# A change to a kernel

A Trainium2 kernel in Tile. Each change is traced through the code before it is run; then its result is given, and at the end why.

## The inputs

From the reference program:

~~~python
D_MODEL = 1024
BATCH = 1
SEQ = 4096
DEPTH = 1
N_META = 16
LRU_WIDTH = 1024
LRU_HEADS = 8
LRU_BLOCK = LRU_WIDTH // LRU_HEADS
CONV_WIDTH = 4
LRU_C = 8.0
RET_HEADS = 8
RET_QK_DIM = 64
RET_V_DIM = 128
RET_QK_WIDTH = RET_HEADS * RET_QK_DIM
RET_WIDTH = RET_HEADS * RET_V_DIM
CHUNK = 128
ROPE_BASE = 10000.0
MIX_WIDTH = LRU_WIDTH + RET_WIDTH
SPLIT_SIZES = (LRU_WIDTH, LRU_WIDTH, RET_QK_WIDTH, RET_QK_WIDTH, RET_WIDTH, RET_WIDTH)
IN_WIDTH = sum(SPLIT_SIZES)
EPS = 1e-6
kernel_name = 'hymba_style_rglru_retention_hybrid'
_first_inputs = setup_inputs
_narrow_inputs = setup_inputs
~~~

The reference program's inputs, by name, type and shape:

~~~text
x: float32 [1, 4096, 1024]
meta_tokens: float32 [16, 1024]
norm_gain: float32 [1, 1024]
w_in: float32 [1, 1024, 5120]
conv_w: float32 [1, 4, 1024]
conv_b: float32 [1, 1024]
w_rg: float32 [1, 8, 128, 128]
b_rg: float32 [1, 1024]
w_ig: float32 [1, 8, 128, 128]
b_ig: float32 [1, 1024]
lru_lambda: float32 [1, 1024]
ret_norm_gain: float32 [1, 1024]
w_out: float32 [1, 2048, 1024]
final_norm_gain: float32 [1024]
~~~

## The kernel

This version passes the check below. Parts that the changes do not touch are left out, as marked.

~~~python
import math
from contextlib import ExitStack
import numpy as np
import concourse.bass as bass
import concourse.tile as tile
from concourse import mybir
from concourse._compat import with_exitstack
F32 = mybir.dt.float32
F32R = mybir.dt.float32r
AF = mybir.ActivationFunctionType
ALU = mybir.AluOpType
PSUM = bass.MemoryType.PSUM
DRAM = bass.MemoryType.DRAM
P = 128
D = 1024
KT = D // P
SEQ = 4096
NM = 16
NT = SEQ // P
HEADS = 8
QK = 64
VD = 128
EPS = 1e-6
LW = 1024
TB = 512
NBIG = 28
@with_exitstack
def hybrid_kernel(ctx: ExitStack, tc: tile.TileContext, xa, xt, x, meta, w_in, w_out,
# ... lines 29 to 31 left out
    cpool = ctx.enter_context(tc.tile_pool(name="const", bufs=1))
    big = ctx.enter_context(tc.tile_pool(name="big", bufs=NBIG))
    raws = ctx.enter_context(tc.tile_pool(name="raws", bufs=6))
    dpool = ctx.enter_context(tc.tile_pool(name="dpool", bufs=1, space=DRAM))
    psp = ctx.enter_context(tc.tile_pool(name="psp", bufs=2, space=PSUM))
    acd = ctx.enter_context(ExitStack())
    mp = acd.enter_context(tc.tile_pool(name="mp", bufs=2))
    ydram = [dpool.tile([P, 16, P], F32, name=f"ydram{n}") for n in range(NT)]
    def const(shape, name, src=None, dtype=F32):
        t = cpool.tile(shape, dtype, name=name)
        if src is not None:
            nc.sync.dma_start(out=t, in_=src)
        return t
# ... lines 45 to 58 left out
    cm2 = const([P, 8], "cm2")
    def rsqrt_mean(dst, src, np_, cols, scale):
        nc.gpsimd.tensor_scalar(dst, src, scale, EPS, op0=ALU.mult, op1=ALU.add)
        nc.gpsimd.tensor_tensor(dst, dst, pm_half[:np_, :cols], op=ALU.pow)
    def channel_constants():
        nc.vector.tensor_scalar(hb, vec[:, 2:4, :], 0.5, None, op0=ALU.mult)
# ... lines 65 to 67 left out
        tmp = {}
        for nm in ("ee", "nabs", "z", "zp", "w", "w2", "acc", "ml", "sp"):
            tmp[nm] = const([P, 8], "lam_" + nm)
        ee, nabs, z, zp, w, w2, acc, ml, sp = tmp.values()
        nc.vector.memset(ee, math.e)
        nc.scalar.activation(nabs, lam, AF.Abs)
        nc.vector.tensor_scalar(nabs, nabs, -1.0, None, op0=ALU.mult)
        nc.gpsimd.tensor_tensor(z, ee, nabs, op=ALU.pow)
        nc.vector.tensor_scalar(zp, z, 2.0, None, op0=ALU.add)
        nc.vector.reciprocal(zp, zp)
        nc.vector.tensor_tensor(w, z, zp, op=ALU.mult)
        nc.vector.tensor_tensor(w2, w, w, op=ALU.mult)
        nc.vector.memset(acc, 1.0 / 19.0)
        for n in range(17, 0, -2):
            nc.vector.tensor_tensor(acc, acc, w2, op=ALU.mult)
            nc.vector.tensor_scalar(acc, acc, 1.0 / n, None, op0=ALU.add)
        nc.vector.tensor_tensor(acc, acc, w, op=ALU.mult)
        nc.vector.tensor_scalar(ml, lam, -1.0, 0.0, op0=ALU.mult, op1=ALU.max)
        nc.vector.scalar_tensor_tensor(sp, acc, 2.0, ml, op0=ALU.mult, op1=ALU.add)
        nc.vector.tensor_scalar(c4, sp, 2.0, None, op0=ALU.mult)
        nc.vector.tensor_scalar(cm2, sp, -4.0, None, op0=ALU.mult)
    def split(src, hi, lo, scale=None):
        if scale is None:
            nc.scalar.activation(hi, src, AF.Identity)
            nc.vector.tensor_tensor(lo, src, hi.bitcast(F32), op=ALU.subtract)
        else:
            nc.scalar.activation(hi, src, AF.Identity, scale=scale)
            nc.vector.scalar_tensor_tensor(lo, src, scale, hi.bitcast(F32),
                                           op0=ALU.mult, op1=ALU.subtract)
    def mm3(ps, a, b, start, stop):
        (ah, al), (bh, bl) = a, b
        nc.tensor.matmul(ps, ah, bh, start=start, stop=False)
        nc.tensor.matmul(ps, ah, bl, start=False, stop=False)
        nc.tensor.matmul(ps, al, bh, start=False, stop=stop)
    w_lru = w_in.rearrange("(k p) c -> p k c", p=P)
    idf = None
    def lru_weight(ph, b, kind, fast):
        c0 = kind * LW + (4 * ph + b) * P
        raw = raws.tile([P, KT, P], F32, tag="raw", name="lraw")
        nc.sync.dma_start(out=raw, in_=w_lru[:, :, c0:c0 + P])
        hi = big.tile([P, KT, P], F32R, tag="b", name="lwh")
        lo = big.tile([P, KT, P], F32R, tag="b", name="lwl")
        if fast:
            for k in range(KT):
                split(raw[:, k], hi[:, k], lo[:, k], scale=gain[:, k:k + 1])
        else:
            nc.gpsimd.tensor_tensor(raw, raw, gain.unsqueeze(2).to_broadcast([P, KT, P]), op=ALU.mult)
            split(raw, hi, lo)
        return hi, lo
    def gate_weight(ph):
        raw = raws.tile([P, 2, 4, P], F32, tag="raw", name="graw")
        nc.sync.dma_start(out=raw[:, 0], in_=w_rg[4 * ph:4 * ph + 4].rearrange("h i j -> i h j"))
        nc.sync.dma_start(out=raw[:, 1], in_=w_ig[4 * ph:4 * ph + 4].rearrange("h i j -> i h j"))
        hi = big.tile([P, 2, 4, P], F32R, tag="b", name="gwh")
        lo = big.tile([P, 2, 4, P], F32R, tag="b", name="gwl")
        split(raw, hi, lo)
        return hi, lo
    rws, rxs = {}, {}
    def ret_w(ph, kind, k2):
        if (ph, kind, k2) not in rws:
            raw = raws.tile([P, 2, 512], F32, tag="raw", name="cwraw")
            if kind == 0:
                for s in range(2):
                    c0 = 2048 + 512 * s + 256 * ph
                    nc.sync.dma_start(out=raw[:, :, s * 256:(s + 1) * 256],
                                      in_=w_lru[:, 2 * k2:2 * k2 + 2, c0:c0 + 256])
            else:
                c0 = 2048 + 1024 * kind + 512 * ph
                nc.sync.dma_start(out=raw, in_=w_lru[:, 2 * k2:2 * k2 + 2, c0:c0 + 512])
            hi = big.tile([P, 2, 512], F32R, tag="b", name="cwh")
            lo = big.tile([P, 2, 512], F32R, tag="b", name="cwl")
            for k in range(2):
                split(raw[:, k], hi[:, k], lo[:, k], scale=gain[:, 2 * k2 + k:2 * k2 + k + 1])
            rws[ph, kind, k2] = (hi, lo)
        return rws[ph, kind, k2]
    def ret_x(ph, n):
        if (ph, n) not in rxs:
            if n < 0:
                raw = raws.tile([P, KT, NM], F32, tag="raw", name="mraw")
                nc.sync.dma_start(out=raw, in_=xa[:, :, 0:NM])
                xm = big.tile([P, KT, P], F32R, tag="b", name="xm")
                nc.gpsimd.memset(xm.bitcast(F32), 0.0)
                split(raw, xm[:, :, 0:NM], xm[:, :, 32:32 + NM])
                rxs[ph, n] = xm
            else:
                raw = raws.tile([P, KT, P], F32, tag="raw", name="xraw")
                nc.sync.dma_start(out=raw, in_=xt[n])
                hi = big.tile([P, KT, P], F32R, tag="b", name="xhi")
                lo = big.tile([P, KT, P], F32R, tag="b", name="xlo")
                nc.scalar.activation(hi, raw, AF.Identity)
                nc.gpsimd.tensor_tensor(lo, raw, hi.bitcast(F32), op=ALU.subtract)
                rxs[ph, n] = (hi, lo)
        return rxs[ph, n]
    wst = [[[dpool.tile([P, 2, 512], F32, name=f"wst{h}_{i}_{g}") for g in range(2)] for i in range(8)]
           for h in range(2)]
    hdram = [dpool.tile([P, D], F32, name=f"hdram{n}") for n in range(NT)]
    def stage_w(h, k):
        r = []
        for kk in (k, k + 4):
            t = raws.tile([P, 2, 512], F32, tag="raw", name="sraw")
            r0 = (8 * h + kk) * P
            nc.sync.dma_start(out=t, in_=w_out[r0:r0 + P, :].rearrange("p (c d) -> p c d", c=2))
            nc.gpsimd.tensor_scalar(t, t, wsc[:, 8 * h + kk:8 * h + kk + 1], None, op0=ALU.mult)
            r.append(t)
        (b11, b12), (b21, b22) = [(t[:, 0], t[:, 1]) for t in r]
        def put(i, src):
            store.dma_start(out=wst[h][i][k // 2][:, k % 2, :], in_=src)
        put(1, b11)
        put(2, b21)
        put(3, b22)
        nc.gpsimd.tensor_tensor(b11, b12, b11, op=ALU.subtract)
        put(5, b11)
        nc.gpsimd.tensor_tensor(b12, b22, b12, op=ALU.subtract)
        put(7, b12)
        nc.gpsimd.tensor_tensor(b22, b22, b11, op=ALU.subtract)
        put(6, b22)
        nc.gpsimd.tensor_tensor(b21, b21, b22, op=ALU.subtract)
        put(4, b21)
    wo, ys = {}, {}
    xwp = None
    ORDER = ((1, 0), (6, 1), (7, 2), (5, 3), (2, 0), (4, 2), (3, 3))
    def out_w(h, i, g):
        if (h, i, g) not in wo:
            raw = raws.tile([P, 2, 512], F32, tag="raw", name="oraw")
            nc.sync.dma_start(out=raw, in_=wst[h][i][g])
            pool = xwp if i in (3, 4) or (i, g) == (2, 1) else big
            hi = pool.tile([P, 2, 512], F32R, tag="b", name="owh")
            lo = pool.tile([P, 2, 512], F32R, tag="b", name="owl")
            split(raw, hi, lo)
            wo[h, i, g] = (hi, lo)
        return wo[h, i, g]
    def out_y(h, n0, n1):
        raw = []
        for n in (n0, n1):
            t = raws.tile([P, 2, 4, P], F32, tag="raw", name="yraw")
            nc.sync.dma_start(out=t, in_=ydram[n][:, 8 * h:8 * h + 8, :].rearrange("p (g k) t -> p g k t", g=2))
            raw.append(t)
        (a11, a12), (a21, a22) = [(t[:, 0], t[:, 1]) for t in raw]
        y = {}
        def part(i, src):
            t = big.tile([P, 2, 4, P], F32R, tag="b", name="yop")
            split(src, t[:, 0], t[:, 1])
            y[i] = t
        s1 = osp.tile([P, 4, P], F32, name="s1")
        s2 = osp.tile([P, 4, P], F32, name="s2")
        part(1, a11)
        nc.vector.tensor_tensor(s1, a21, a22, op=ALU.add)
        nc.vector.tensor_tensor(s2, s1, a11, op=ALU.subtract)
        part(6, s2)
        nc.vector.tensor_tensor(a21, a11, a21, op=ALU.subtract)
        part(7, a21)
        part(5, s1)
        part(2, a12)
        part(4, a22)
        nc.vector.tensor_tensor(s2, a12, s2, op=ALU.subtract)
        part(3, s2)
        return y
    bounds = [0, NM + 2 * P] + [NM + 4 * P + TB * i for i in range(8)]
    ttiles = []
    for i in range(len(bounds) - 1):
        lo_, hi_ = bounds[i], bounds[i + 1]
        ttiles.append((lo_, hi_ - lo_, list(range(max(0, (lo_ - NM) // P), (hi_ - NM) // P))))
    rrow = [dpool.tile([1, TB], F32, name=f"rrow{i}") for i in range(len(ttiles))]
    with ExitStack() as ab:
        tp = ab.enter_context(tc.tile_pool(name="ab_t", bufs=1))
        def stats_tile(n):
            xn = raws.tile([P, D], F32, tag="raw", name="xn")
            if n < 0:
                nc.sync.dma_start(out=xn[:NM], in_=meta)
                nc.scalar.activation(xn[:NM], xn[:NM], AF.Square, accum_out=ssum[:NM, NT:NT + 1])
                rsqrt_mean(rstd[:NM, NT:NT + 1], ssum[:NM, NT:NT + 1], NM, 1, 1.0 / D)
                nc.gpsimd.tensor_copy(out=rstd[32:32 + NM, NT:NT + 1], in_=rstd[:NM, NT:NT + 1])
            else:
                nc.sync.dma_start(out=xn, in_=x[n * P:(n + 1) * P, :])
                nc.scalar.activation(xn, xn, AF.Square, accum_out=ssum[:, n:n + 1])
                rsqrt_mean(rstd[:, n:n + 1], ssum[:, n:n + 1], P, 1, 1.0 / D)
        def stats(i):
            t0, T, tiles = ttiles[i]
            if i == 0:
                stats_tile(-1)
            for n in tiles:
                stats_tile(n)
            if i > 0:
                store.dma_start(out=rrow[i][0, :T].rearrange("(n p) -> p n", p=P),
                                in_=rstd[:, tiles[0]:tiles[-1] + 1])
        def load_rb(ph, i):
            t0, T, tiles = ttiles[i]
            rb = mp.tile([P, TB], F32, tag="rb", name="rb", bufs=2)
            if ph == 0 and i == 0:
                pr = psp.tile([P, TB], F32, tag="c", name="pr")
                nc.tensor.matmul(pr[:, 0:NM], rstd[:NM, NT:NT + 1].to_broadcast([NM, P]), idf[:NM, :NM],
                                 start=True, stop=True)
                for j, n in enumerate(tiles):
                    nc.tensor.matmul(pr[:, NM + j * P:NM + (j + 1) * P],
                                     rstd[:, n:n + 1].to_broadcast([P, P]), idf, start=True, stop=True)
                nc.vector.tensor_copy(out=rb[:, :T], in_=pr[:, :T])
                store.dma_start(out=rrow[i][:, :T], in_=rb[0:1, :T])
            else:
                nc.sync.dma_start(out=rb[:, :T],
                                  in_=rrow[i][:, :T].partition_broadcast(P).rearrange("a b c -> a (b c)"))
            return rb
        def load_x(i, k2):
            t0, T, tiles = ttiles[i]
            raw = raws.tile([P, 2, TB], F32, tag="raw", name="xraw")
            nc.sync.dma_start(out=raw[:, :, :T], in_=xa[:, 2 * k2:2 * k2 + 2, t0:t0 + T])
            hi = big.tile([P, 2, TB], F32R, tag="b", name="xhi")
            lo = big.tile([P, 2, TB], F32R, tag="b", name="xlo")
            if i == 0 and k2 >= 2:
                nc.scalar.activation(hi[:, :, :T], raw[:, :, :T], AF.Identity)
                nc.gpsimd.tensor_tensor(lo[:, :, :T], raw[:, :, :T], hi[:, :, :T].bitcast(F32), op=ALU.subtract)
            else:
                split(raw[:, :, :T], hi[:, :, :T], lo[:, :, :T])
            return hi, lo
        def proj(ps, wt, parts, T):
            whi, wlo = wt
            for k in range(KT):
                hi, lo = parts[k // 2]
                mm3(ps[:, :T], (whi[:, k, :], wlo[:, k, :]), (hi[:, k % 2, :T], lo[:, k % 2, :T]),
                    k == 0, k == KT - 1)
        def block_front(ph, i, b, px, rb, T):
            ch = 4 * ph + b
            xl = mp.tile([P, 3 + TB], F32, tag="xlb", name="xlb", bufs=2)
            if i == 0:
                nc.vector.memset(xl[:, 0:3], 0.0)
            else:
                nc.vector.tensor_copy(out=xl[:, 0:3], in_=hist[:, b, :])
            nc.vector.tensor_tensor(xl[:, 3:3 + T], px[:, :T], rb[:, :T], op=ALU.mult)
            nc.vector.tensor_copy(out=hist[:, b, :], in_=xl[:, T:T + 3])
            xc = mp.tile([P, TB], F32, tag="xc", name="xc", bufs=2)
            head = nc.scalar.activation(xc[:, :T], xl[:, 3:3 + T], AF.Identity,
                                 bias=vec[:, 1, ch:ch + 1], scale=vec[:, 9, ch:ch + 1])
            for j in range(3):
                conv = nc.vector.scalar_tensor_tensor(xc[:, :T], xl[:, j:j + T], vec[:, 6 + j, ch:ch + 1],
                                               xc[:, :T], op0=ALU.mult, op1=ALU.add)
            xch = mp.tile([P, TB], F32R, tag="xch", name="xch", bufs=2)
            xcl = mp.tile([P, TB], F32R, tag="xcl", name="xcl", bufs=2)
            split(xc[:, :T], xch[:, :T], xcl[:, :T])
            return xc, xch, xcl, conv, head
        def block_back(ph, gw, st, T):
            b, xc, xch, xcl, pg, rb = st
            ch = 4 * ph + b
            ps = []
            for g in range(2):
                pgt = psp.tile([P, TB], F32, tag="cd"[g], name="pgt")
                mm3(pgt[:, :T], (gw[0][:, g, b, :], gw[1][:, g, b, :]), (xch[:, :T], xcl[:, :T]), True, True)
                ps.append(pgt)
            sg = tp.tile([P, TB], F32, tag="sg", name="sg", bufs=5)
            tg = mp.tile([P, TB], F32, tag="tg", name="tg", bufs=1)
            nc.vector.tensor_tensor(sg[:, :T], pg[:, :T], rb[:, :T], op=ALU.mult)
            nc.scalar.activation(tg[:, :T], sg[:, :T], AF.Tanh, scale=0.5)
            nc.vector.scalar_tensor_tensor(sg[:, :T], tg[:, :T], 1.0, sg[:, :T], op0=ALU.add, op1=ALU.mult)
            a = tp.tile([P, TB], F32, tag="a", name="a", bufs=4)
            t = tp.tile([P, TB], F32, tag="t", name="t", bufs=4)
            m = tp.tile([P, TB], F32, tag="m", name="m", bufs=4)
            nc.scalar.activation(a[:, :T], ps[0][:, :T], AF.Tanh, bias=hb[:, 0, ch:ch + 1], scale=0.5)
            nc.scalar.activation(m[:, :T], ps[1][:, :T], AF.Tanh, bias=hb[:, 1, ch:ch + 1], scale=0.5)
            nc.scalar.activation(t[:, :T], a[:, :T], AF.Tanh, bias=c4[:, ch:ch + 1], scale=c4[:, ch:ch + 1])
            ex = nc.scalar.activation(a[:, :T], a[:, :T], AF.Exp, bias=cm2[:, ch:ch + 1], scale=cm2[:, ch:ch + 1])
            nc.vector.scalar_tensor_tensor(m[:, :T], m[:, :T], 1.0, xc[:, :T], op0=ALU.add, op1=ALU.mult)
            return b, a, t, m, sg, ex
        def tail_roots(backs, T):
            with tc.issue_after(backs[-1][-1].ins):
                for b, a, t, m, sg, ex in backs:
                    nc.scalar.activation(t[:, :T], t[:, :T], AF.Sqrt, scale=0.25)
        def tail(ph, i, back, T, tiles):
            b, a, t, m, sg, ex = back
            ch = 4 * ph + b
            nc.vector.scalar_tensor_tensor(t[:, :T], a[:, :T], 1.0, t[:, :T], op0=ALU.add, op1=ALU.mult)
            nc.vector.tensor_tensor(m[:, :T], m[:, :T], t[:, :T], op=ALU.mult)
            nc.vector.tensor_tensor_scan(t[:, :T], a[:, :T], m[:, :T],
                                         0.0 if i == 0 else carry[:, b:b + 1],
                                         op0=ALU.mult, op1=ALU.add)
            nc.vector.tensor_copy(out=carry[:, b:b + 1], in_=t[:, T - 1:T])
            nc.vector.tensor_tensor(sg[:, :T], sg[:, :T], t[:, :T], op=ALU.mult)
            o = NM if i == 0 else 0
            for j, n in enumerate(tiles):
                store.dma_start(out=ydram[n][:, ch, :], in_=sg[:, o + j * P:o + (j + 1) * P])
        lw, gws, xparts = {}, {}, {}
        def get_w(ph, b, kind, fast=False):
            if (ph, b, kind) not in lw:
                lw[ph, b, kind] = lru_weight(ph, b, kind, fast)
            return lw[ph, b, kind]
        def get_x(ph, i, k2):
            if (ph, i, k2) not in xparts:
                xparts[ph, i, k2] = load_x(i, k2)
            return xparts[ph, i, k2]
        def get_g(ph):
            if ph not in gws:
                gws[ph] = gate_weight(ph)
            return gws[ph]
# ... lines 358 to 360 left out
        def finish(prev, conv=None):
            nonlocal backs, tails
            ph, gw, st, Tp, pi_, ptiles = prev
            backs.append(block_back(ph, gw, st, Tp))
            if len(backs) == 4:
                tail_roots(backs, Tp)
                tails = [(ph, pi_, bk, Tp, ptiles) for bk in backs]
                backs = []
            if tails and conv is not None:
                with tc.issue_after(conv.ins):
                    tail(*tails.pop(0))
        for ph in range(2):
            for i, (t0, T, tiles) in enumerate(ttiles):
# ... lines 374 to 384 left out
                for b in range(4):
                    px = psp.tile([P, TB], F32, tag="a", name="px")
                    proj(px, get_w(ph, b, 0), parts, T)
                    pg = psp.tile([P, TB], F32, tag="b", name="pg")
# ... lines 389 to 433 left out
    with ExitStack() as cd:
        tp = cd.enter_context(tc.tile_pool(name="cd_t", bufs=2, reuse_waits="tile"))
        kp = cd.enter_context(tc.tile_pool(name="cd_c", bufs=2, reuse_waits="tile"))
        pads = []
        for nm in ("qbh", "qbl", "sbh", "sbl"):
            t = kp.tile([P, 2, 2, P], F32R, name=nm, bufs=1)
            nc.gpsimd.memset(t.bitcast(F32), 0.0)
            pads.append(t)
        qbh, qbl, sbh, sbl = pads
        def transpose4(dst, src):
            sv = src.rearrange("p (a g e) -> p a g e", a=4, g=4)
            for g in range(4):
                for q in range(4):
                    ins = nc.vector.transpose(dst[32 * g:32 * g + 32, :, 32 * q:32 * q + 32],
                                              sv[32 * q:32 * q + 32, :, g, :])
            return ins
        def state_parts():
            for j in range(2):
                r = slice(64 * j, 64 * j + 64)
                nc.scalar.copy(out=sbh[r, :, j, :], in_=state[r])
                nc.vector.tensor_tensor(sbl[r, :, j, :], state[r], sbh[r, :, j, :].bitcast(F32), op=ALU.subtract)
        late = []
        for ph in range(2):
            wts = {}
            def weights(kind):
                return [ret_w(ph, kind, k2) for k2 in range(4)]
            def proj(kind, xs):
                wt = weights(kind)
                ps = psp.tile([P, 512], F32, tag="abb"[kind], name=f"ps{kind}")
                xh, xl = xs
                for k in range(KT):
                    hi, lo = wt[k // 2]
                    mm3(ps, (xh[:, k, :], xl[:, k, :]), (hi[:, k % 2], lo[:, k % 2]), k == 0, k == KT - 1)
                return ps
            def proj_meta(kind, xm, c0):
                wt = weights(kind)
                ps = psp.tile([P, 512], F32, tag="ab"[kind], name=f"psm{kind}")
# ... lines 471 to 475 left out
                t = mp.tile([NM, 512], F32, tag="mm", name="mt", bufs=4)
                nc.scalar.activation(t[:, c0:], ps[32:32 + NM, c0:], AF.Identity, scale=rm32)
                r = mp.tile([NM, 512], F32, tag="mm", name="mr", bufs=4)
                nc.vector.scalar_tensor_tensor(r[:, c0:], ps[:NM, c0:], rm, t[:, c0:], op0=ALU.mult, op1=ALU.add)
                return r
            def rope(src, tg, rows, h0, h1, col, dcols):
                nh = h1 - h0
                pv = src[:rows, h0 * QK:h1 * QK].rearrange("p (h d) -> p h d", d=QK)
                m1 = mp.tile([P, 8, QK], F32, tag="tg", name="m1", bufs=1)
                m2 = mp.tile([P, 8, QK], F32, tag="xc", name="m2")
                rd = mp.tile([P, 8, QK], F32, tag="rb", name="rd")
                if col is None:
                    sc = dcols
                else:
                    sc = mp.tile([P, 8], F32, tag="sc", name="sc")
# ... lines 491 to 501 left out
            def front_qk(n):
                cur = {"n": n, "xs": ret_x(ph, n)}
                tg = mp.tile([P, 128], F32, tag="trig", name="tg")
                nc.sync.dma_start(out=tg, in_=trig[n])
                pqk = proj(0, cur["xs"])
                rd = rope(pqk, tg, P, 0, 8, n, dc[:, 0, :])
                kn = tp.tile([P, 2, 256], F32R, tag="kn", name="kn")
                split(rd[:, 4:8].rearrange("p h d -> p (h d)"), kn[:, 0], kn[:, 1])
                cur["rd"], cur["kn"] = rd, kn
                return cur
            def front_v(cur):
                n = cur["n"]
                pv_ = proj(1, cur["xs"])
                v = mp.tile([P, 512], F32, tag="xc", name="v")
                nc.scalar.activation(v, pv_, AF.Identity, scale=rstd[:, n:n + 1])
                cur["v"] = v
                if n < NT - 1:
                    vh = mp.tile([P, 512], F32R, tag="xch", name="vh")
                    vl = mp.tile([P, 512], F32R, tag="xcl", name="vl")
                    split(v, vh, vl)
                    cur["vs"] = (vh, vl)
            def front_g(cur):
                n = cur["n"]
                pg = proj(2, cur["xs"])
                gs = tp.tile([P, 512], F32, tag="gs", name="gs")
                th = tp.tile([P, 512], F32, tag="th", name="th", bufs=1)
                hr = tp.tile([P, 1], F32, tag="hr", name="hr")
# ... lines 529 to 533 left out
                pT = tp.tile([P, 4, P], F32, tag="pT", name="pT", bufs=1)
                cur["tr"] = transpose4(pT, cur["rd"].rearrange("p h d -> p (h d)"))
                qh = tp.tile([P, 4, P], F32R, tag="qh", name="qh")
                ql = tp.tile([P, 4, P], F32R, tag="ql", name="ql")
# ... lines 538 to 543 left out
            def back_s(st):
                qh, ql = st["q"]
                pS = psp.tile([P, 4, P], F32, tag="c", name="pS")
                for p2 in range(2):
                    mm3(pS[:, 2 * p2:2 * p2 + 2, :], (qh[:, 2 + p2, :], ql[:, 2 + p2, :]),
                        (qbh[:, p2], qbl[:, p2]), True, True)
                sm = tp.tile([P, 4, P], F32, tag="sm", name="sm")
                nc.vector.tensor_tensor(sm, pS, msk.rearrange("p (h c) -> p h c", c=P), op=ALU.mult)
                st["sm"] = sm
            def back_o(st):
                n, sm, v, kn = st["n"], st["sm"], st["v"], st["kn"]
                qh, ql = st["q"]
                po = psp.tile([P, 4, VD], F32, tag="d", name="po")
                for p2 in range(2):
# ... lines 558 to 563 left out
                if n < NT - 1:
                    vh, vl = st["vs"]
                    pkv = psp.tile([P, 2, 2, VD], F32, tag="d", name="pkv")
                    for p2 in range(2):
# ... lines 568 to 570 left out
                    for p2 in range(2):
                        for j in range(2):
                            r = slice(64 * j, 64 * j + 64)
                            nc.vector.scalar_tensor_tensor(state[r, p2, :], state[r, p2, :], dc[r, 2, p2:p2 + 1],
                                                           pkv[r, p2, j, :], op0=ALU.mult, op1=ALU.add)
                    state_parts()
                mv = tp.tile([P, 4, 2], F32, tag="mv", name="mv")
                bs = tp.tile([P, 4, 6], F32, tag="bs", name="bs")
# ... lines 579 to 581 left out
                rs = tp.tile([P, 4], F32, tag="rs", name="rs")
                rsqrt_mean(rs, mv[:, :, 1], P, 4, 1.0)
                nb = tp.tile([P, 4], F32, tag="nb", name="nb")
                nc.gpsimd.tensor_tensor(nb, mv[:, :, 0], rs, op=ALU.mult)
                nc.gpsimd.tensor_scalar(nb, nb, -1.0, None, op0=ALU.mult)
                on = mp.tile([P, 4, VD], F32, tag="xlb", name="on")
                for h in range(4):
                    nc.scalar.activation(on[:, h, :], po[:, h, :], AF.Identity, bias=nb[:, h:h + 1],
                                         scale=rs[:, h:h + 1])
                st["on"] = on
            def back_g(st):
                on = st["on"]
                nc.vector.tensor_tensor(on, on, st["gs"].rearrange("p (h d) -> p h d", d=VD), op=ALU.mult)
            def back_y(st, ph=ph):
                n, on = st["n"], st["on"]
                yt = mp.tile([P, 4, P], F32, tag="mm", name="yt", bufs=4)
                if ph == 1 and n >= NT - 2:
                    py = psp.tile([P, 4, P], F32, tag="c", name="py")
                    for h in range(4):
                        nc.tensor.transpose(py[:, h, :], on[:, h, :], idf)
                    nc.scalar.copy(out=yt, in_=py)
                else:
                    transpose4(yt, on.rearrange("p h d -> p (h d)"))
                store.dma_start(out=ydram[n][:, 8 + 4 * ph:12 + 4 * ph, :], in_=yt)
            msk = kp.tile([P, 4 * P], F32, tag="msk", name="msk", bufs=1)
            dc = mp.tile([P, 3, 8], F32, tag="dc", name="dc")
            tgm = mp.tile([P, 128], F32, tag="trig", name="tgm")
            weights(0)
            xm = ret_x(ph, -1)
            nc.sync.dma_start(out=tgm[:NM], in_=trigm)
            nc.sync.dma_start(out=dc, in_=dec[ph])
            nc.sync.dma_start(out=msk, in_=mask[ph])
            mk = proj_meta(0, xm, 256)
            cur = front_qk(0)
# ... lines 616 to 619 left out
            pkv = psp.tile([P, 2, 2, VD], F32, tag="d", name="pkvm")
# ... lines 621 to 624 left out
            for j in range(2):
                r = slice(64 * j, 64 * j + 64)
                nc.scalar.copy(out=state[r], in_=pkv[r, :, j, :])
            state_parts()
            front_g(cur)
            with tc.issue_after(cur["tr"].ins):
                for st, bg, by in late:
                    bg(st)
                    by(st)
            prev, prev2 = cur, None
            for n in range(1, NT + 1):
                cur = front_qk(n) if n < NT else None
                if n == NT - 1:
                    if ph == 0:
                        for k2 in range(4):
                            ret_w(1, 0, k2)
                    else:
                        for g in range(2):
                            out_w(0, 1, g)
                back_s(prev)
                if cur is not None:
                    front_v(cur)
                if n == NT - 1:
                    if ph == 0:
                        ret_x(1, -1)
                        for k2 in range(4):
                            ret_w(1, 1, k2)
                    else:
                        for g in range(2):
                            out_w(0, 6, g)
                if cur is not None:
                    front_g(cur)
                if n == NT - 1:
                    if ph == 0:
                        ret_x(1, 0)
                    else:
                        for g in range(2):
                            out_w(0, 7, g)
                back_o(prev)
                if ph == 0 and n == NT:
                    late = [(prev2, back_g, back_y), (prev, back_g, back_y)]
                elif prev2 is not None:
                    with tc.issue_after((cur or prev)["tr"].ins):
                        back_g(prev2)
                        back_y(prev2)
                prev, prev2 = cur, prev
            if ph == 1:
                back_g(prev2)
                back_y(prev2)
    acd.close()
    with ExitStack() as ee_:
        xwp = ee_.enter_context(tc.tile_pool(name="e_w", bufs=10, reuse_waits="tile"))
        osp = ee_.enter_context(tc.tile_pool(name="e_s", bufs=2, reuse_waits="tile"))
        gb = osp.tile([P, D], F32, name="gb", bufs=1)
        nc.sync.dma_start(out=gb, in_=fgain.partition_broadcast(P).rearrange("a b c -> a (b c)"))
        nc.vector.tensor_scalar(gb, gb, math.sqrt(D), None, op0=ALU.mult)
        def residual(u, h):
            u["x"] = []
            for n in u["n"]:
                t = raws.tile([P, D], F32, tag="raw", name="xres")
                nc.gpsimd.dma_start(out=t, in_=x[n * P:(n + 1) * P, :] if h == 0 else hdram[n])
                u["x"].append(t)
        def product(u, h, i, b):
            yt, ps = u["y"][i], u["g"][b]
            more = i in (2, 3, 4)
            for k in range(4):
                hi, lo = out_w(h, i, k // 2)
                ah, al = yt[:, 0, k, :], yt[:, 1, k, :]
                bh, bl = hi[:, k % 2], lo[:, k % 2]
                nc.tensor.matmul(ps, ah, bh, start=k == 0 and not more, stop=False, skip_group_check=more)
                nc.tensor.matmul(ps, ah, bl, start=False, stop=False, skip_group_check=more)
                nc.tensor.matmul(ps, al, bh, start=False, stop=k == 3, skip_group_check=more)
        def combine(u, h, i):
            g = u["g"]
            if i == 1:
                u["u"] = osp.tile([P, 512], F32, name="u2")
                nc.scalar.copy(out=u["u"], in_=g[0])
            elif i == 6:
                nc.vector.tensor_tensor(u["u"], u["u"], g[1], op=ALU.add)
            elif i == 7:
                u["w"] = osp.tile([P, 512], F32, name="w2")
                nc.vector.tensor_tensor(u["w"], u["u"], g[2], op=ALU.add)
            elif i == 5:
                x0, x1 = u["x"]
                nc.vector.tensor_tensor(u["w"], u["w"], g[3], op=ALU.add)
                nc.gpsimd.tensor_tensor(x1[:, :512], x1[:, :512], u["u"], op=ALU.add)
                nc.gpsimd.tensor_tensor(x0[:, 512:], x0[:, 512:], u["u"], op=ALU.add)
                nc.gpsimd.tensor_tensor(x1[:, 512:], x1[:, 512:], u["w"], op=ALU.add)
            elif i == 2:
                nc.vector.tensor_tensor(u["x"][0][:, :512], u["x"][0][:, :512], g[0], op=ALU.add)
            elif i == 4:
                nc.vector.tensor_tensor(u["x"][1][:, :512], u["x"][1][:, :512], g[2], op=ALU.add)
                finished(h, u["x"][1], u["n"][1], g[2])
            else:
                nc.vector.tensor_tensor(u["x"][0][:, 512:], u["x"][0][:, 512:], g[3], op=ALU.add)
                finished(h, u["x"][0], u["n"][0], g[3])
        ending = []
        def finished(h, t, n, sq):
            if h == 0:
                nc.gpsimd.dma_start(out=hdram[n], in_=t)
                return
            for c in range(2):
                nc.scalar.activation(sq, t[:, 512 * c:512 * c + 512], AF.Square, accum_out=es[:, n, c:c + 1])
            nc.gpsimd.tensor_scalar(er[:, n:n + 1], es[:, n, 0:1], es[:, n, 1:2], D * EPS,
                                    op0=ALU.add, op1=ALU.add)
            nc.gpsimd.tensor_tensor(er[:, n:n + 1], er[:, n:n + 1], pm_half[:, 0:1], op=ALU.pow)
            ending.append((t, n))
        def end():
            while ending:
                t, n = ending.pop(0)
                nc.vector.scalar_tensor_tensor(t, t, er[:, n:n + 1], gb, op0=ALU.mult, op1=ALU.mult)
                nc.gpsimd.dma_start(out=out[n * P:(n + 1) * P, :], in_=t)
        ahead = {}
        def operands(h, n0, n1):
            if (h, n0) not in ahead:
                ahead[h, n0] = out_y(h, n0, n1)
            return ahead[h, n0]
        for h in range(2):
            groups = [((0, 1), (2, 3))] + [((2 * u, 2 * u + 1),) for u in range(2, 14)]
            groups += [((28, 29), (30, 31))] if h == 0 else [((28, 29),), ((30, 31),)]
            for grp in groups:
                us = [{"n": nn, "y": operands(h, *nn), "g": [psp.tile([P, 512], F32, tag=t, name=f"o{t}")
                                                             for t in "abcd"]} for nn in grp]
                for i, b in ORDER:
                    if i == 7:
                        for u in us:
                            residual(u, h)
                    for u in us:
                        product(u, h, i, b)
                    for u in us:
                        combine(u, h, i)
                    if i == 5:
                        end()
                    if h == 0 and grp[-1][1] == NT - 1:
                        if i in (1, 6):
                            for g in range(2):
                                out_w(1, i, g)
                        elif i == 5:
                            operands(1, 0, 1)
                        elif i == 2:
                            operands(1, 2, 3)
        end()
def _tables():
    f = np.float32
    half = QK // 2
    inv = (10000.0 ** (-np.arange(half, dtype=np.float64) / half)).astype(f)
    ang = (np.arange(NM + SEQ, dtype=f)[:, None] * inv[None, :]).astype(f).astype(np.float64)
    cos, sin = np.cos(ang), np.sin(ang)
    tab = np.concatenate([cos, cos, -sin, sin], axis=1).astype(f)
    trigm = tab[:NM]
    trig = tab[NM:].reshape(NT, P, 128)
    lg = np.log1p(-np.exp2(-5.0 - np.arange(HEADS, dtype=np.float64)))
    idx = np.arange(P, dtype=np.float64)
    mask = np.zeros((2, P, 4, P))
    dec = np.zeros((2, P, 3, 8))
    for h in range(HEADS):
        ph, j = divmod(h, 4)
        ok = idx[None, :] >= idx[:, None]
        mask[ph, :, j, :] = np.where(ok, np.exp(-P * lg[h]), 0.0)
        dec[ph, :, 0, j] = np.exp((idx + 1.0) * lg[h])
        dec[ph, :, 0, 4 + j] = np.exp((P - 1.0 - idx) * lg[h]) * QK ** -0.5
        dec[ph, :NM, 1, 4 + j] = np.exp((NM - 1.0 - idx[:NM]) * lg[h]) * QK ** -0.5
    for ph in range(2):
        for p2 in range(2):
            for j in range(2):
                dec[ph, 64 * j:64 * j + 64, 2, p2] = np.exp(P * lg[4 * ph + 2 * p2 + j])
    return trig, trigm, mask.reshape(2, P, 4 * P).astype(f), dec.astype(f)
def kernel(**inputs):
    import concourse.bacc as _bacc
    from concourse.bass_utils import run_bass_kernel_spmd as _run
    i = {k: np.asarray(v) for k, v in inputs.items()}
    x = i["x"][0]
# ... lines 797 to 801 left out
    arrays = {
        "xa": np.concatenate([i["meta_tokens"], x]).reshape(NM + SEQ, KT, P).transpose(2, 1, 0),
        "xt": x.reshape(NT, P, KT, P).transpose(0, 3, 2, 1),
        "x": x,
        "meta": i["meta_tokens"],
# ... lines 807 to 820 left out
    for name, a in arrays.items():
        a = np.ascontiguousarray(a)
        feed[f"in_{name}_dram"] = a
        args.append(nc.dram_tensor(f"in_{name}_dram", a.shape, mybir.dt.from_np(a.dtype),
                                   kind="ExternalInput").ap())
    args.append(nc.dram_tensor("out_0_dram", (SEQ, D), F32, kind="ExternalOutput").ap())
    with tile.TileContext(nc, schedule_with_timeline_sim=True) as tc:
        hybrid_kernel(tc, *args)
    r = _run(nc, [feed], core_ids=[0])
    return r.results[0]["out_0_dram"].reshape(1, SEQ, D)
~~~

## The check

Each version is built for the chip and then run in the instruction-level simulator with its race detector on. The run must end, and the outputs must be finite and agree with the reference within bounds. A version can fail by a data race, a semaphore race, a deadlock, NaN or inf, wrong values, a read of memory that it has not written, or a refusal by the build. The simulator fills memory that was never written with NaN and refuses most reads of bytes that still belong to an earlier tile. Tile gives a tile its slot at its first write; tiles of one tag take their slots in the order in which the code first writes them, while other ready work may be reordered; a deadlock over slots is found when the kernel is built.

## Change 1, to the kernel above

~~~diff
--- before.py
+++ after.py
@@ -183,45 +183,49 @@
         put(6, b22)
         nc.gpsimd.tensor_tensor(b21, b21, b22, op=ALU.subtract)
         put(4, b21)
-    wo, ys = {}, {}
+    wo = {}
     xwp = None
+    chain = []
+    def load(out_, in_):
+        with ExitStack() as st:
+            if chain:
+                st.enter_context(tc.issue_after(chain.pop().ins))
+            chain.append(nc.sync.dma_start(out=out_, in_=in_))
     ORDER = ((1, 0), (6, 1), (7, 2), (5, 3), (2, 0), (4, 2), (3, 3))
     def out_w(h, i, g):
         if (h, i, g) not in wo:
             raw = raws.tile([P, 2, 512], F32, tag="raw", name="oraw")
-            nc.sync.dma_start(out=raw, in_=wst[h][i][g])
+            load(raw, wst[h][i][g])
             pool = xwp if i in (3, 4) or (i, g) == (2, 1) else big
             hi = pool.tile([P, 2, 512], F32R, tag="b", name="owh")
             lo = pool.tile([P, 2, 512], F32R, tag="b", name="owl")
             split(raw, hi, lo)
             wo[h, i, g] = (hi, lo)
         return wo[h, i, g]
-    def out_y(h, n0, n1):
-        raw = []
-        for n in (n0, n1):
-            t = raws.tile([P, 2, 4, P], F32, tag="raw", name="yraw")
-            nc.sync.dma_start(out=t, in_=ydram[n][:, 8 * h:8 * h + 8, :].rearrange("p (g k) t -> p g k t", g=2))
-            raw.append(t)
-        (a11, a12), (a21, a22) = [(t[:, 0], t[:, 1]) for t in raw]
-        y = {}
-        def part(i, src):
+    class Unit:
+        def __init__(self, h, n0, n1):
+            self.h, self.n, self.y, self.raw = h, (n0, n1), {}, None
+        def load(self):
+            self.raw = []
+            for n in self.n:
+                t = raws.tile([P, 2, 4, P], F32, tag="raw", name="yraw")
+                load(t, ydram[n][:, 8 * self.h:8 * self.h + 8, :].rearrange("p (g k) t -> p g k t", g=2))
+                self.raw.append(t)
+        def operand(self, i):
+            if self.raw is None:
+                self.load()
+            (a11, a12), (a21, a22) = [(t[:, 0], t[:, 1]) for t in self.raw]
+            if i == 6:
+                self.s1 = osp.tile([P, 4, P], F32, name="s1")
+                nc.vector.tensor_tensor(self.s1, a21, a22, op=ALU.add)
+                nc.vector.tensor_tensor(a21, a11, a21, op=ALU.subtract)
+                nc.vector.tensor_tensor(a11, self.s1, a11, op=ALU.subtract)
+            elif i == 3:
+                nc.vector.tensor_tensor(a12, a12, a11, op=ALU.subtract)
+            src = {1: a11, 6: a11, 7: a21, 5: getattr(self, "s1", None), 2: a12, 4: a22, 3: a12}[i]
             t = big.tile([P, 2, 4, P], F32R, tag="b", name="yop")
             split(src, t[:, 0], t[:, 1])
-            y[i] = t
-        s1 = osp.tile([P, 4, P], F32, name="s1")
-        s2 = osp.tile([P, 4, P], F32, name="s2")
-        part(1, a11)
-        nc.vector.tensor_tensor(s1, a21, a22, op=ALU.add)
-        nc.vector.tensor_tensor(s2, s1, a11, op=ALU.subtract)
-        part(6, s2)
-        nc.vector.tensor_tensor(a21, a11, a21, op=ALU.subtract)
-        part(7, a21)
-        part(5, s1)
-        part(2, a12)
-        part(4, a22)
-        nc.vector.tensor_tensor(s2, a12, s2, op=ALU.subtract)
-        part(3, s2)
-        return y
+            self.y[i] = t
     bounds = [0, NM + 2 * P] + [NM + 4 * P + TB * i for i in range(8)]
     ttiles = []
     for i in range(len(bounds) - 1):
@@ -678,49 +682,56 @@
         gb = osp.tile([P, D], F32, name="gb", bufs=1)
         nc.sync.dma_start(out=gb, in_=fgain.partition_broadcast(P).rearrange("a b c -> a (b c)"))
         nc.vector.tensor_scalar(gb, gb, math.sqrt(D), None, op0=ALU.mult)
-        def residual(u, h):
-            u["x"] = []
-            for n in u["n"]:
+        def residual(u):
+            u.x = []
+            for n in u.n:
                 t = raws.tile([P, D], F32, tag="raw", name="xres")
-                nc.gpsimd.dma_start(out=t, in_=x[n * P:(n + 1) * P, :] if h == 0 else hdram[n])
-                u["x"].append(t)
-        def product(u, h, i, b):
-            yt, ps = u["y"][i], u["g"][b]
+                load(t, x[n * P:(n + 1) * P, :] if u.h == 0 else hdram[n])
+                u.x.append(t)
+        def product(u, i, b):
+            if i == 1:
+                u.g = [psp.tile([P, 512], F32, tag=t, name=f"o{t}") for t in "abcd"]
+            if i == (2 if u.n[0] < 4 else 7):
+                residual(u)
+            yt, ps = u.y[i], u.g[b]
             more = i in (2, 3, 4)
             for k in range(4):
-                hi, lo = out_w(h, i, k // 2)
+                hi, lo = out_w(u.h, i, k // 2)
                 ah, al = yt[:, 0, k, :], yt[:, 1, k, :]
                 bh, bl = hi[:, k % 2], lo[:, k % 2]
                 nc.tensor.matmul(ps, ah, bh, start=k == 0 and not more, stop=False, skip_group_check=more)
                 nc.tensor.matmul(ps, ah, bl, start=False, stop=False, skip_group_check=more)
                 nc.tensor.matmul(ps, al, bh, start=False, stop=k == 3, skip_group_check=more)
-        def combine(u, h, i):
-            g = u["g"]
+        def combine(u, i):
+            g = u.g
             if i == 1:
-                u["u"] = osp.tile([P, 512], F32, name="u2")
-                nc.scalar.copy(out=u["u"], in_=g[0])
-            elif i == 6:
-                nc.vector.tensor_tensor(u["u"], u["u"], g[1], op=ALU.add)
-            elif i == 7:
-                u["w"] = osp.tile([P, 512], F32, name="w2")
-                nc.vector.tensor_tensor(u["w"], u["u"], g[2], op=ALU.add)
-            elif i == 5:
-                x0, x1 = u["x"]
-                nc.vector.tensor_tensor(u["w"], u["w"], g[3], op=ALU.add)
-                nc.gpsimd.tensor_tensor(x1[:, :512], x1[:, :512], u["u"], op=ALU.add)
-                nc.gpsimd.tensor_tensor(x0[:, 512:], x0[:, 512:], u["u"], op=ALU.add)
-                nc.gpsimd.tensor_tensor(x1[:, 512:], x1[:, 512:], u["w"], op=ALU.add)
-            elif i == 2:
-                nc.vector.tensor_tensor(u["x"][0][:, :512], u["x"][0][:, :512], g[0], op=ALU.add)
+                u.u = osp.tile([P, 512], F32, name="u2")
+                nc.scalar.copy(out=u.u, in_=g[0])
+                return
+            if i == 6:
+                return nc.vector.tensor_tensor(u.u, u.u, g[1], op=ALU.add)
+            if i == 7:
+                u.w = osp.tile([P, 512], F32, name="w2")
+                return nc.vector.tensor_tensor(u.w, u.u, g[2], op=ALU.add)
+            if i == 5:
+                return nc.vector.tensor_tensor(u.w, u.w, g[3], op=ALU.add)
+            x0, x1 = u.x
+            if i == 2:
+                nc.gpsimd.tensor_tensor(x1[:, :512], x1[:, :512], u.u, op=ALU.add)
+                nc.gpsimd.tensor_tensor(x0[:, 512:], x0[:, 512:], u.u, op=ALU.add)
+                nc.gpsimd.tensor_tensor(x1[:, 512:], x1[:, 512:], u.w, op=ALU.add)
+                op = nc.vector.tensor_tensor(x0[:, :512], x0[:, :512], g[0], op=ALU.add)
             elif i == 4:
-                nc.vector.tensor_tensor(u["x"][1][:, :512], u["x"][1][:, :512], g[2], op=ALU.add)
-                finished(h, u["x"][1], u["n"][1], g[2])
+                op = nc.vector.tensor_tensor(x1[:, :512], x1[:, :512], g[2], op=ALU.add)
+                finished(u, 1, g[2])
             else:
-                nc.vector.tensor_tensor(u["x"][0][:, 512:], u["x"][0][:, 512:], g[3], op=ALU.add)
-                finished(h, u["x"][0], u["n"][0], g[3])
+                op = nc.vector.tensor_tensor(x0[:, 512:], x0[:, 512:], g[3], op=ALU.add)
+                finished(u, 0, g[3])
+            return op
         ending = []
-        def finished(h, t, n, sq):
-            if h == 0:
+        def finished(u, j, sq):
+            t, n = u.x[j], u.n[j]
+            if u.h == 0:
                 nc.gpsimd.dma_start(out=hdram[n], in_=t)
                 return
             for c in range(2):
@@ -734,35 +745,31 @@
                 t, n = ending.pop(0)
                 nc.vector.scalar_tensor_tensor(t, t, er[:, n:n + 1], gb, op0=ALU.mult, op1=ALU.mult)
                 nc.gpsimd.dma_start(out=out[n * P:(n + 1) * P, :], in_=t)
-        ahead = {}
-        def operands(h, n0, n1):
-            if (h, n0) not in ahead:
-                ahead[h, n0] = out_y(h, n0, n1)
-            return ahead[h, n0]
+        steps = []
         for h in range(2):
-            groups = [((0, 1), (2, 3))] + [((2 * u, 2 * u + 1),) for u in range(2, 14)]
-            groups += [((28, 29), (30, 31))] if h == 0 else [((28, 29),), ((30, 31),)]
+            groups = [(0, 2)] + [(2 * v,) for v in range(2, 16)]
             for grp in groups:
-                us = [{"n": nn, "y": operands(h, *nn), "g": [psp.tile([P, 512], F32, tag=t, name=f"o{t}")
-                                                             for t in "abcd"]} for nn in grp]
-                for i, b in ORDER:
-                    if i == 7:
-                        for u in us:
-                            residual(u, h)
-                    for u in us:
-                        product(u, h, i, b)
-                    for u in us:
-                        combine(u, h, i)
-                    if i == 5:
-                        end()
-                    if h == 0 and grp[-1][1] == NT - 1:
-                        if i in (1, 6):
-                            for g in range(2):
-                                out_w(1, i, g)
-                        elif i == 5:
-                            operands(1, 0, 1)
-                        elif i == 2:
-                            operands(1, 2, 3)
+                us = [Unit(h, n, n + 1) for n in grp]
+                steps += [(u, i, b) for i, b in ORDER for u in us]
+        ready = 0
+        for s, (u, i, b) in enumerate(steps):
+            while ready < min(len(steps), s + 10):
+                v, j, _ = steps[ready]
+                if j not in v.y:
+                    v.operand(j)
+                ready += 1
+            if s == 0:
+                for j, _ in ORDER:
+                    for g in range(2):
+                        out_w(0, j, g)
+            product(u, i, b)
+            op = combine(u, i)
+            if i == 5:
+                with tc.issue_after(op.ins):
+                    end()
+            if u.h == 0 and u.n[1] == NT - 1:
+                for g in range(2):
+                    out_w(1, i, g)
         end()
 def _tables():
     f = np.float32
~~~

### Trace

1. The hunks, in order.
- `ys` is removed. `chain` and `load` are added: sync DMAs, each issued after the previous one.
- `out_w` loads its `raw` slot through `load`; its `big` and `xwp` tiles are unchanged.
- `out_y` becomes `Unit`: two `yraw` in tag `raw` (6 slots), one `big` tile per operand, `s1` in `osp`. `s2` is gone and results go in place into `a11`, `a21`, `a12`.
- `residual` moves to sync. It runs at i=2 for units below 4, else at i=7.
- `product` allocates the PSUM tiles a to d (2 each). `combine` moves three gpsimd adds from i=5 to i=2 and returns an op.
- `finished` takes the unit. The group loop becomes a list `steps` with a ten-step operand lookahead, an early load of all h=0 weights, and a weight swap in the last h=0 unit. `end()` is under `issue_after`.

2. Names. Inside `Unit.load`, the call `load(t, ...)` looks past class scope, so it finds the enclosing function and does not recurse. `osp` and `xwp` are closure variables assigned before any unit operates; the `out_w` calls in the retention part use i=1, 6, 7, which take `big`. In the group list the comprehension uses `v`, so nothing needed is shadowed. `op` is used only for i=5, where `combine` returns the vector add; the `None` at i=1 is never dereferenced.

3. Operand arithmetic. Order is 1, 6, 7, 5, 2, 4, 3.
- Operand 1 splits the original `a11`.
- At 6: s1=a21+a22, then a21=a11−a21 with the original `a11`, then a11=s1−a11, which is the old s2.
- 7 takes `a21`, 5 takes `s1`, 2 takes the unmodified `a12`, 4 takes the unmodified `a22`.
- At 3: a12=a12−a11, the old a12−s2, after operand 2 was split.
Each value equals the old one. The in-place writes name exactly the same elements as their inputs, and Tile orders them against the earlier splits.

4. Combination. u=P1+P6 and w=u+P7+P5 are complete before i=2. `nc.gpsimd.tensor_tensor(x1[:, :512], x1[:, :512], u.u` and its two companions use SBUF only, legal for GpSimd, which the Trainium skill's PSUM page bars from PSUM. Then g[0]=P1+P2, g[2]=P7+P4 and g[3]=P5+P3 are added to the same halves as before. The adds of i=4 and i=3 are traced after those, so x0 and x1 are complete when `finished` reads them.

5. PSUM. `u.g` is made at i=1; first writes come at i=1 (a), 6 (b), 7 (c), 5 (d), each with `start=k == 0 and not more`. The later i=2, 4, 3 matmuls lack start and add into the same bank, as the accumulation bits stay set: nothing else starts in that tile's bank meanwhile. Units 0 and 2 hold two slots of each tag. Unit 4 needs `a` at step 14, and unit 0 leaves it at step 8; `c` at step 16 against step 10; `d` at step 17 against step 12. All releases are traced earlier.

6. `big`, 28 slots. At s=0 the lookahead makes operands 1, 6, 7, 5, 2 of two units: 10 tiles. Weights for 1, 6, 7 hold 12, giving 22; then 5 takes 4 and (2,0) takes 2, giving 28. `xwp` takes (2,1)=2, 4=4, 3=4, giving 10 of 10. Does s=1 fit? Its operand needs the slot of unit 0's y[1], last read by product 0, already traced. Each later step frees one y and takes one. At the last h=0 unit the weights of i are last read by that step's product, and `out_w(1, i, g)` takes equal numbers from the same pools. The total stays 28.

7. `raw`, h=0 start. Four yraw plus two slots cycled by eight oraw. Unit 0's operand 3 is step 12, made at s=3; unit 2's is step 13, at s=4; so four slots return. Unit 4 loads at s=5. Residuals at s=8 and s=9 bring 2+2+2=6. Unit 4's operand 3 is step 20, at s=11; unit 6 loads at s=12 into those two slots. It fits. A middle h=0 unit has at most two x and two yraw, plus x tiles that are about to retire.

8. `raw` at the h=0/h=1 seam. Let unit 30 of h=0 start at step B. The h=1 units 0 and 2 load at s=B−2 and B−1, and keep four slots until B+10 and B+11. Unit 30's residual at B+2 takes the other two. Then `out_w(1, 7, 0)` at B+2 finds no slot. Is that a deadlock? It waits for x1, released by the store of step B+5. Steps B+3 to B+6 read operands made by s=B−3, h=0 weights already resident, PSUM tiles with free slots, and x already loaded. Queued behind the blocked load are later sync loads and later `big` and `xwp` tiles of h=1; none is read by steps B+3 to B+6. The hdram store is on gpsimd, not on the chained queue. So x1 and x0 retire, and the remaining oraw cycle through their slots. The wait ends.

9. `raw` at the h=1 start. Let it start at C=B+7. Units 0 and 2 take x at C+8 and C+9, with unit 4's yraw: 6. In h=1 x stays until `end()`, next called at unit 4's i=5, step C+17. Unit 6's yraw load at C+12 takes unit 4's, freed at C+11. Then unit 4's residual at C+16 needs two slots while 4 x and 2 yraw are live. It can be served by `end()` at C+17, traced later. Does `end()` need unit 4's x? It is issued after `op`, the add `u.w, u.w, g[3]`, which needs product 5, y[5] (made at s=C+8) and `w`; no x. Its own inputs are the x and `er` of units 0 and 2. So the cycle does not close. The output DMAs release four slots and unit 4's x proceeds. Loads chained behind it start with unit 8's at C+19, not needed before that.

10. Later h=1 units with base b: the next unit's yraw is loaded at b−2, the previous x is live until `end()` at b+3, and own x comes at b+2: 2+2+2=6. Next load at b+5, after yraw is freed at b+4. The last x leave by the final `end()`.

11. `load` chain and DRAM. The edge is NoSync and orders issue only; the Trainium skill's DMA page says the same queue does not order completion. Data order must come from Tile's tracking: `hdram`, `wst` and `ydram` are DRAM tiles, so reads of `hdram[n]` wait on the gpsimd store's semaphore. All `raw` first writes in this phase go through `load`, so chain order and tag order agree. No opposing edge exists.

12. `osp`. `s1` lives from operand 6 to operand 5, with at most two live. `u2` and `w2` live to i=2: units 0 and 2 end at steps 8 and 9, unit 4 starts at 14. One pair of tiles, `s2`, is removed, so space shrinks.

13. The printed lines of `back_o`, `front_g` and others are partial, but the diff does not touch them. Forecast: a pass. The riskiest access is unit 4's residual load in h=1 with all six `raw` slots held; it is closed by `return nc.vector.tensor_tensor(u.w, u.w, g[3], op=ALU.add)`, which needs no x, so `end()` can free the slots. The remaining risk is the exact fill of `big` and `raw`.

Verdict before the run: it passes the check (chance of passing: 82 in 100).

### Result

The version passed the check. It also gave the right result on a Trainium2 chip.

## Why change 1 passed

A near version deadlocked:

~~~text
DeadlockException: Deadlock detected!
Tile oraw_21813 (needed by I-21814, InstDMACopy from kernel.py::192) is waiting for a slot of tag 'raw' of pool 'raws' (bufs=6); all of that tag's slots are held by xres_21763, xres_21765, xres_21788, xres_21790, yraw_21781, yraw_21783.
Tile oa_22010 (needed by I-22014, InstMatmult from kernel.py::700) is waiting for a slot of tag 'a' of pool 'psp' (bufs=2); all of that tag's slots are held by oa_21687, oa_21708.
If the tiles on a line above must be live at the same time, raise bufs= for their tag or give some of them another tag.
  line 828, in kernel: with tile.TileContext(nc, schedule_with_timeline_sim=True) as tc:
~~~

From that version to this one (the hunks that bear on the fault; 4 others are left out):

~~~diff
--- before.py
+++ after.py
@@ -685,10 +687,10 @@
             for n in u.n:
                 t = raws.tile([P, D], F32, tag="raw", name="xres")
-                nc.gpsimd.dma_start(out=t, in_=x[n * P:(n + 1) * P, :] if u.h == 0 else hdram[n])
+                load(t, x[n * P:(n + 1) * P, :] if u.h == 0 else hdram[n])
                 u.x.append(t)
         def product(u, i, b):
             if i == 1:
                 u.g = [psp.tile([P, 512], F32, tag=t, name=f"o{t}") for t in "abcd"]
-            if i == 7:
+            if i == (2 if u.n[0] < 4 else 7):
                 residual(u)
             yt, ps = u.y[i], u.g[b]
@@ -712,11 +714,11 @@
                 u.w = osp.tile([P, 512], F32, name="w2")
                 return nc.vector.tensor_tensor(u.w, u.u, g[2], op=ALU.add)
+            if i == 5:
+                return nc.vector.tensor_tensor(u.w, u.w, g[3], op=ALU.add)
             x0, x1 = u.x
-            if i == 5:
-                op = nc.vector.tensor_tensor(u.w, u.w, g[3], op=ALU.add)
+            if i == 2:
                 nc.gpsimd.tensor_tensor(x1[:, :512], x1[:, :512], u.u, op=ALU.add)
                 nc.gpsimd.tensor_tensor(x0[:, 512:], x0[:, 512:], u.u, op=ALU.add)
                 nc.gpsimd.tensor_tensor(x1[:, 512:], x1[:, 512:], u.w, op=ALU.add)
-            elif i == 2:
                 op = nc.vector.tensor_tensor(x0[:, :512], x0[:, :512], g[0], op=ALU.add)
             elif i == 4:
@@ -757,4 +759,8 @@
                     v.operand(j)
                 ready += 1
+            if s == 0:
+                for j, _ in ORDER:
+                    for g in range(2):
+                        out_w(0, j, g)
             product(u, i, b)
             op = combine(u, i)
~~~

The tight place is the first h=0 pair, in the six `raw` slots. In the near version `if i == 7:` gave units 0 and 2 their four xres. Between them, the ten-step lookahead loaded unit 4's two yraw. That is six, the holders the message lists.

The next raw tile is likely the lazy weight load `out_w(0, 5, 0)`. Counting ids from xres_21790 through its DMA, twelve matmuls, the w2 tile and its add, and unit 4's operand 6 lands on oraw_21813.

That weight is read by unit 0's product 5. The xres go only after later products, and unit 4's yraw only at operands whose `big` tiles are first written after the weight's in the code, so the slots wait for the weight and the weight for a slot. Likely oa_22010 is unit 4's bank, with oa_21687 and oa_21708 held by units 0 and 2, still short of product 2.

Here `out_w(0, j, g)` runs for all of `ORDER` at s=0, with four yraw live and two slots to cycle, and `if i == (2 if u.n[0] < 4 else 7):` delays those xres. Which of the two suffices alone is not run.

The earlier passing kernel also took four xres before the i=5 weights, but it made no yraw for the next unit there, leaving two slots. The rule follows from the message: at least one of a tag's slots must free without the waiting tile.

The trace in hindsight. Step 7 decided it: "Four yraw plus two slots cycled by eight oraw", then xres at s=8 and s=9 for 2+2+2=6. That is the place where the near version stuck. Steps 6, 8, 9 and 10 recount correctly: 28 `big` tiles, 10 in `xwp`, unit 4's wait at C+16, which `end()` at C+17 can end.

Step 13 named the h=1 residual as riskiest; the near run stopped earlier, in the first h=0 pair, which step 7 had closed. The result settles the doubt over the exact fill of `big` and `raw`. The chip run settles the result there as well. No deciding step rested on left-out lines.

To carry over. When operands are prefetched several steps ahead in a tag that lazily loaded weights also use, count the slots at each weight's first load, and check that at least one holder can free without that weight.
